# Hybrid mixer block: delta-rule recurrence, convolution branches and gated feed-forward network

A Trainium2 kernel in Tile, and a series of changes to it. Each change is traced through the code, then its result is given.

The kernel normalises 1024 rows of width 1024, transposes them into `hT` as high and low float32r parts, and forms each projection with three matmuls per 128-row block. Projections, low-rank paths and convolution branches store into the DRAM tiles `mixd`, `sgd` and `ycat`. Eight `Unit` objects, four head pairs by two halves of 512 tokens, run the recurrence in chunks of 64; `weave` interleaves `s3` of one unit with `s4` and `s6` of the previous unit and `s1` and `s2` of the next, and `fill` adds projection work between steps. The output projection, residual, gated feed-forward blocks and final normalisation follow. Semaphores are generated from tracked reads and writes, and each tag in `RING` gives the number of slots that its tiles share.

## The inputs

The reference program's inputs, by name, type and shape:

~~~text
x: float32 [1, 1024, 1024]
w_in: float32 [1, 1024, 2816]
mu_rkv: float32 [1, 1536]
mu_wag: float32 [1, 3, 1024]
w0: float32 [1, 512]
w1: float32 [1, 1024, 64]
w2: float32 [1, 64, 512]
a0: float32 [1, 512]
a1: float32 [1, 1024, 64]
a2: float32 [1, 64, 512]
g1: float32 [1, 1024, 128]
g2: float32 [1, 128, 512]
k_k: float32 [1, 512]
k_a: float32 [1, 512]
r_k: float32 [1, 8, 64]
lnx_g: float32 [1, 512]
lnx_b: float32 [1, 512]
sc_conv_w: float32 [1, 3, 256]
cf_conv_w: float32 [1, 31, 256]
cf_conv_b: float32 [1, 256]
cf_ln_g: float32 [1, 256]
cf_ln_b: float32 [1, 256]
w_o: float32 [1, 1024, 1024]
w_gate: float32 [1, 1024, 2816]
w_up: float32 [1, 1024, 2816]
w_down: float32 [1, 2816, 1024]
pre_mix_g: float32 [1, 1024]
post_mix_g: float32 [1, 1024]
pre_ffn_g: float32 [1, 1024]
post_ffn_g: float32 [1, 1024]
~~~

## The kernel

This version passes the check below.

~~~python
import math
from contextlib import ExitStack
import concourse.bass as bass
import concourse.tile as tile
from concourse import mybir
from concourse._compat import with_exitstack
F32 = mybir.dt.float32
F32R = mybir.dt.float32r
AF = mybir.ActivationFunctionType
ALU = mybir.AluOpType
AX = mybir.AxisListType
PSUM = bass.MemoryType.PSUM
DRAM = bass.MemoryType.DRAM
T = 1024
D = 1024
H = 512
NH = T // H
KT = D // 128
HID = 2816
NHID = HID // 128
KAP = math.exp(-0.5)
C_ID, C_TRI, C_BONES, C_CEN, C_LN = 0, 128, 256, 384, 512
C_MSTR, C_MINC, C_MOFF, C_I64, C_TT0, C_BIND, C_BM, C_MSEL = 640, 704, 768, 832, 896, 1152, 1154, 1156
C_N = 1158
FILL = 0.45
WB = 4
LOW = 0
V_MU, V_A0, V_KK, V_KA, V_RK, V_LG, V_LB = 0, 12, 16, 20, 24, 28, 32
V_SC, V_CFW, V_CFB, V_CFG, V_CFLB, V_PRE, V_PREF, V_WAG = 36, 42, 104, 106, 108, 110, 118, 126
V_N = 150
@with_exitstack
def tile_hymba_trunk(ctx, tc, x, w_in, vecs, w_l, w2a, a2, g2, w_o, w_gate, w_up, w_down,
                     gains, consts, out):
    nc = tc.nc
    te, ve, sc, gp, sy = nc.tensor, nc.vector, nc.scalar, nc.gpsimd, nc.sync
    cp = ctx.enter_context(tc.tile_pool(name="const", bufs=1))
    dr = ctx.enter_context(tc.tile_pool(name="scratch", bufs=1, space=DRAM))
    tp = ctx.enter_context(tc.tile_pool(name="acts", bufs=2))
    wp = ctx.enter_context(tc.tile_pool(name="weights", bufs=2))
    mp = ctx.enter_context(tc.tile_pool(name="work", bufs=1))
    sp = ctx.enter_context(tc.tile_pool(name="small", bufs=3))
    pA = ctx.enter_context(tc.tile_pool(name="pA", bufs=2, space=PSUM))
    pB = ctx.enter_context(tc.tile_pool(name="pB", bufs=4, space=PSUM))
    pS = ctx.enter_context(tc.tile_pool(name="pS", bufs=1, space=PSUM))
    cst = cp.tile([128, C_N], F32, name="cst")
    sy.dma_start(out=cst, in_=consts)
    vec = cp.tile([128, V_N], F32, name="vec")
    sy.dma_start(out=vec, in_=vecs)
    neg_half = cp.tile([128, 1], F32, name="neg_half")
    gp.memset(neg_half, -0.5)
    ident = cst[:, C_ID:C_ID + 128]
    def v1(col):
        return vec[:, col:col + 1]
    RING = {"e": 4, "ez": 4, "ld": 5, "am": 3, "AT": 1, "bv": 3, "sh": 2,  "RT": 3, "Vtok": 3, "Lo": 2, "Atok": 2,
            "Td": 1, "Nb": 1, "ZA": 4, "AKB": 2, "KB": 1, "Mg": 1, "yz": 1, "QM": 1, "Ac": 1, "Tc": 1, "tm": 1, "TT": 2}
    def wt(name, tag, shape, dtype=F32):
        return mp.tile(shape, dtype, name=name, tag=tag, bufs=RING[tag])
    ycat = dr.tile([D, T], F32, name="ycat")
    x1d = dr.tile([T, D], F32, name="x1d")
    mixd = [[[dr.tile([128, H], F32, name=f"mix{g}_{p}_{h}") for h in range(NH)] for p in range(4)] for g in range(5)]
    sgd = [dr.tile([H, 512], F32, name=f"sgd{h}") for h in range(NH)]
    def split(raw, hi, lo):
        sc.copy(hi, raw)
        ve.tensor_tensor(out=lo, in0=raw, in1=hi.bitcast(F32), op=ALU.subtract)
    def wsplit(raw, shape):
        hi = wp.tile(shape, F32R, name="whi", tag="whi", bufs=WB)
        lo = wp.tile(shape, F32R, name="wlo", tag="wlo", bufs=WB)
        split(raw, hi, lo)
        return hi, lo
    def weight(src):
        parts = []
        with tc.high_priority():
            for q in range(2):
                raw = wp.tile([128, 4, 128], F32, name="wraw", tag="wraw", bufs=3)
                sy.dma_start(out=raw, in_=src[:, 4 * q:4 * q + 4, :])
                parts.append(wsplit(raw, [128, 4, 128]))
        return parts
    def mm_unit(ps, w, act, stop=True):
        for k in range(KT):
            hi, lo = w[k // 4]
            mm3(ps, hi[:, k % 4, :], lo[:, k % 4, :], act[:, 0, k, :], act[:, 1, k, :], k == 0, stop and k == KT - 1)
            yield 0.65
    def mm3(ps, lhi, llo, rhi, rlo, start, stop):
        te.matmul(ps, lhsT=lhi, rhs=rhi, start=start, stop=False)
        te.matmul(ps, lhsT=lhi, rhs=rlo, start=False, stop=False)
        te.matmul(ps, lhsT=llo, rhs=rhi, start=False, stop=stop)
    def rsqrt_rows(pool, ssq, n, name):
        var = pool.tile([128, 1], F32, name=name + "v", tag="rsv")
        ve.tensor_scalar(out=var, in0=ssq, scalar1=1.0 / n, scalar2=1e-6, op0=ALU.mult, op1=ALU.add)
        rs = pool.tile([128, 1], F32, name=name + "r", tag="rsr")
        gp.tensor_tensor(out=rs, in0=var, in1=neg_half, op=ALU.pow)
        return rs
    def transpose_split(rows, gcol, hi, lo):
        for k in range(KT):
            pt = pB.tile([128, H], F32, name="pt", tag="b")
            for j in range(4):
                te.transpose(pt[:, j * 128:(j + 1) * 128], rows[j][:, k * 128:(k + 1) * 128], ident)
            sc.activation(hi[:, k, :], pt, AF.Copy, scale=v1(gcol + k))
            ve.scalar_tensor_tensor(out=lo[:, k, :], in0=pt, scalar=v1(gcol + k), in1=hi[:, k, :].bitcast(F32),
                                    op0=ALU.mult, op1=ALU.subtract)
    hT = []
    for h in range(NH):
        rows = []
        for j in range(4):
            t0 = h * H + j * 128
            xt = wt("xt", ("KB", "Mg", "QM")[(4 * h + j) % 3], [128, D])
            sy.dma_start(out=xt, in_=x[t0:t0 + 128, :])
            xs = wt("xs", "ZA" if h == 0 else ("AKB", "AKB", "yz", "QM")[j], [128, D])
            ssq = sp.tile([128, 1], F32, name="ssq", tag="ssq")
            sc.activation(xs, xt, AF.Square, accum_out=ssq)
            rs = rsqrt_rows(sp, ssq, D, "xn")
            ve.tensor_scalar(out=xs, in0=xt, scalar1=rs, scalar2=None, op0=ALU.mult)
            rows.append(xs)
        hh = tp.tile([128, 2, KT, H], F32R, name="hT", tag="T")
        transpose_split(rows, V_PRE, hh[:, 0], hh[:, 1])
        hT.append(hh)
    def t2(name, tag="e", w=H):
        return wt(name, tag, [128, w])
    def yz(name, shape):
        return wt(name, "yz", shape)
    def pb(name):
        return pB.tile([128, H], F32, name=name, tag="b")
    omu = mp.tile([128, 12], F32, name="omu")
    ve.tensor_scalar(out=omu, in0=vec[:, V_MU:V_MU + 12], scalar1=-1.0, scalar2=1.0, op0=ALU.mult, op1=ALU.add)
    oka = mp.tile([128, 4], F32, name="oka")
    ve.tensor_scalar(out=oka, in0=vec[:, V_KA:V_KA + 4], scalar1=-1.0, scalar2=1.0, op0=ALU.mult, op1=ALU.add)
    def unit(w, h, name, box):
        ps = pA.tile([128, H], F32, name=name, tag="a")
        yield from mm_unit(ps, w, hT[h])
        box.append(ps)
    def shift_tile(name, prev, n, tag="sh"):
        t = t2(name, tag, H + n)
        if prev is None:
            gp.memset(t[:, 0:n], 0.0)
        else:
            gp.tensor_copy(out=t[:, 0:n], in_=prev[:, H:H + n])
        return t
    def row_rstd(sqs, rhs, nrhs, scale, eps, name, floor=False, tag="e"):
        pn = pS.tile([128, 4, nrhs], F32, name=name + "p", tag="s")
        for j in range(4):
            for q, sq in enumerate(sqs):
                te.matmul(pn[:, j, :], lhsT=sq[:, j * 128:(j + 1) * 128], rhs=rhs,
                          start=(q == 0), stop=(q == len(sqs) - 1))
        va = sp.tile([128, 4, nrhs], F32, name=name + "v", tag="va")
        if floor:
            ve.tensor_scalar(out=va, in0=pn, scalar1=eps, scalar2=None, op0=ALU.max)
        else:
            ve.tensor_scalar(out=va, in0=pn, scalar1=scale, scalar2=eps, op0=ALU.mult, op1=ALU.add)
        rs = sp.tile([128, 4, nrhs], F32, name=name + "r", tag="rs")
        gp.tensor_tensor(out=rs, in0=va, in1=neg_half.unsqueeze(2).to_broadcast([128, 4, nrhs]), op=ALU.pow)
        rx = t2(name + "x", tag)
        gp.tensor_copy(out=rx.rearrange("p (j q c) -> p j q c", j=4, q=nrhs),
                       in_=rs.unsqueeze(3).to_broadcast([128, 4, nrhs, 128 // nrhs]))
        return rx
    def bcast_rows(rx, name):
        pr = pb(name)
        for j in range(4):
            te.transpose(pr[:, j * 128:(j + 1) * 128], rx[:, j * 128:(j + 1) * 128], ident)
        return pr
    cfa = [[None, None], [None, None]]
    def cf_group(i):
        vals = []
        wv = weight(w_in[18 + i])
        for h in range(NH):
            box = []
            yield from unit(wv, h, "pv", box)
            t = t2("cfv", "am")
            sc.copy(t, box[0])
            vals.append(t)
        wg = weight(w_in[20 + i])
        u = None
        for h in range(NH):
            box = []
            yield from unit(wg, h, "pg", box)
            sg = t2("cfs")
            sc.activation(sg, box[0], AF.Sigmoid)
            prev = u
            u = mp.tile([128, H + 30], F32, name="cfu", tag=("ZA", "AKB")[i], bufs=RING[("ZA", "AKB")[i]])
            if prev is None:
                gp.memset(u[:, 0:30], 0.0)
            else:
                gp.tensor_copy(out=u[:, 0:30], in_=prev[:, H:H + 30])
            ve.tensor_tensor(out=u[:, 30:], in0=vals[h], in1=sg, op=ALU.mult)
            taps.append(cf_taps(i, h, u))
    def cf_taps(i, h, u):
        acc = t2("cfa", "ld")
        ve.tensor_scalar(out=acc, in0=u[:, 0:H], scalar1=v1(V_CFW + i * 31), scalar2=v1(V_CFB + i),
                         op0=ALU.mult, op1=ALU.add)
        for q in range(1, 31):
            ve.scalar_tensor_tensor(out=acc, in0=u[:, q:q + H], scalar=v1(V_CFW + i * 31 + q), in1=acc,
                                    op0=ALU.mult, op1=ALU.add)
            yield
        cfa[i][h] = acc
    taps = []
    def tap():
        while taps:
            if next(taps[0], 1) is None:
                return
            taps.pop(0)
    def cf_units():
        for i in range(2):
            yield from cf_group(i)
    def cf_norm(h):
        pm = pb("cfm")
        for i in range(2):
            te.matmul(pm, lhsT=cst[:, C_LN:C_LN + 128], rhs=cfa[i][h], start=(i == 0), stop=(i == 1))
        sqs = []
        for i in range(2):
            xc = cfa[i][h]
            ve.tensor_tensor(out=xc, in0=xc, in1=pm, op=ALU.subtract)
            sq = t2("cfq")
            sc.activation(sq, xc, AF.Square)
            sqs.append(sq)
        pr = bcast_rows(row_rstd(sqs, cst[:, C_LN:C_LN + 2], 2, 1.0, 1e-5, "cfr"), "cfb")
        for i in range(2):
            xc = cfa[i][h]
            ve.tensor_tensor(out=xc, in0=xc, in1=pr, op=ALU.mult)
            z = t2("cfz")
            sc.activation(z, xc, AF.Identity, scale=v1(V_CFG + i), bias=v1(V_CFLB + i))
            s = t2("cfg")
            sc.activation(s, xc, AF.Sigmoid, scale=v1(V_CFG + i), bias=v1(V_CFLB + i))
            gp.tensor_tensor(out=z, in0=z, in1=s, op=ALU.mult)
            sy.dma_start(out=ycat[768 + i * 128:896 + i * 128, h * H:(h + 1) * H], in_=z)
    def lora():
        w2s = wt("w2s", "AT", [65, 512])
        sy.dma_start(out=w2s, in_=w2a)
        a2s = wt("a2s", "Td", [128, 512])
        sy.dma_start(out=a2s[64:128, :], in_=a2)
        g2s = wt("g2s", "Lo", [128, 512])
        sy.dma_start(out=g2s, in_=g2)
        for j in range(2):
            raw = wt("lraw", "yz", [128, KT, 128])
            sy.dma_start(out=raw, in_=w_l[j])
            wb = wt("lwb", "Mg", [128, KT, 128])
            wag = vec[:, V_WAG:V_WAG + 24].rearrange("p (m k) -> p m k", m=3)
            parts = [(0, 0, 64), (1, 64, 128)] if j == 0 else [(2, 0, 128)]
            for m, a, b in parts:
                gp.tensor_tensor(out=wb[:, :, a:b], in0=raw[:, :, a:b],
                                 in1=wag[:, m, :].unsqueeze(2).to_broadcast([128, KT, b - a]), op=ALU.mult)
            wa = raw
            gp.tensor_tensor(out=wa, in0=raw, in1=wb, op=ALU.subtract)
            sh = []
            for src in (wb, wa):
                ws = [wsplit(src[:, 4 * q:4 * q + 4, :], [128, 4, 128]) for q in range(2)]
                for h in range(NH):
                    box = []
                    yield from unit(ws, h, "pl", box)
                    if src is wb:
                        t = shift_tile("lsh", sh[0] if h else None, 1, "ez")
                        sc.copy(t[:, 1:H + 1], box[0])
                        sh.append(t)
                        continue
                    z = t2("lz", "am")
                    ve.tensor_tensor(out=z, in0=box[0], in1=sh[h][:, 0:H], op=ALU.add)
                    if j == 0:
                        zw = wt("zw", "am", [65, H])
                        gp.memset(zw[64:65, :], 1.0)
                        sc.activation(zw[0:64, :], z[0:64, :], AF.Tanh)
                        for q in range(4):
                            pw = pb("pw")
                            te.matmul(pw, lhsT=zw[:, q * 128:(q + 1) * 128], rhs=w2s, start=True, stop=True)
                            o = t2("sgo", "ez")
                            sc.activation(o, pw, AF.Sigmoid)
                            gp.dma_start(out=sgd[h][q * 128:(q + 1) * 128, :], in_=o)
                        for p in range(4):
                            pa_ = pb("pa_")
                            te.matmul(pa_, lhsT=a2s[64:128, p * 128:(p + 1) * 128], rhs=z[64:128, :],
                                      start=True, stop=True)
                            o = t2("ao", "ez")
                            sc.activation(o, pa_, AF.Sigmoid, bias=v1(V_A0 + p))
                            gp.dma_start(out=mixd[3][p][h], in_=o)
                    else:
                        sc.activation(z, z, AF.Sigmoid)
                        for p in range(4):
                            pg = pb("pg")
                            te.matmul(pg, lhsT=g2s[:, p * 128:(p + 1) * 128], rhs=z, start=True, stop=True)
                            o = t2("go", "ez")
                            sc.copy(o, pg)
                            gp.dma_start(out=mixd[4][p][h], in_=o)
    def rkv_units(p):
        for g in (1, 0, 2):
            w = weight(w_in[g * 4 + p])
            prev = None
            col = g * 4 + p
            for h in range(NH):
                box = []
                yield from unit(w, h, "prkv", box)
                raw = shift_tile("prw", prev, 1)
                prev = raw
                sc.copy(raw[:, 1:H + 1], box[0])
                t = t2("pm", "am")
                sc.activation(t, box[0], AF.Copy, scale=omu[:, col:col + 1])
                m = t2("m", "am")
                ve.scalar_tensor_tensor(out=m, in0=raw[:, 0:H], scalar=v1(V_MU + col), in1=t,
                                        op0=ALU.mult, op1=ALU.add)
                gp.dma_start(out=mixd[g][p][h], in_=m)
                yield 0.65
    def sc_units(i):
        cv = []
        w = weight(w_in[14 + i])
        for h in range(NH):
            box = []
            yield from unit(w, h, "psc", box)
            cc = t2("scc", "am")
            sc.copy(cc, box[0])
            cv.append(cc)
        w = weight(w_in[16 + i])
        u = None
        for h in range(NH):
            box = []
            yield from unit(w, h, "psu", box)
            u = shift_tile("scu", u, 2)
            ve.tensor_tensor(out=u[:, 2:H + 2], in0=box[0], in1=cv[h], op=ALU.mult)
            acc = cv[h]
            wc = V_SC + i * 3
            ve.tensor_scalar(out=acc, in0=u[:, 0:H], scalar1=v1(wc), scalar2=None, op0=ALU.mult)
            for q in (1, 2):
                ve.scalar_tensor_tensor(out=acc, in0=u[:, q:q + H], scalar=v1(wc + q), in1=acc,
                                        op0=ALU.mult, op1=ALU.add)
        w = weight(w_in[12 + i])
        for h in range(NH):
            box = []
            yield from unit(w, h, "psb", box)
            ve.tensor_tensor(out=cv[h], in0=box[0], in1=cv[h], op=ALU.mult)
            sy.dma_start(out=ycat[512 + i * 128:640 + i * 128, h * H:(h + 1) * H], in_=cv[h])
    state = {}
    hs = [slice(0, 64), slice(64, 128)]
    mstr = cst[:, C_MSTR:C_MSTR + 64].unsqueeze(1).unsqueeze(1).to_broadcast([128, 4, 2, 64])
    minc = cst[:, C_MINC:C_MINC + 64].unsqueeze(1).unsqueeze(1).to_broadcast([128, 4, 2, 64])
    def tt4(j):
        return slice(j * 128, (j + 1) * 128)
    def c64(t):
        return t.rearrange("p (c t) -> p c t", t=64)
    class Unit:
        def __init__(self, p, h):
            self.p, self.h = p, h
            self.pc = slice(p * 128, (p + 1) * 128)
        def ld(self, name, src, tag="ld"):
            t = t2(name, tag)
            sy.dma_start(out=t, in_=src)
            return t
        def s0(self):
            p, h = self.p, self.h
            self.sg = t2("sg", "ld")
            sy.dma_start(out=self.sg.rearrange("p (j c) -> p j c", j=4),
                         in_=sgd[h].rearrange("(j p) c -> p j c", p=128)[:, :, self.pc])
            self.k = self.ld("k", mixd[1][p][h])
            self.a = self.ld("a", mixd[3][p][h])
            self.r = self.ld("r", mixd[0][p][h])
            self.v = self.ld("v", mixd[2][p][h])
        def s1(self):
            p, h = self.p, self.h
            sg, k, a, r, v = self.sg, self.k, self.a, self.r, self.v
            RT = self.RT = t2("RT", "RT")
            pcu = pb("pcu")
            for j in range(4):
                te.matmul(pcu[:, tt4(j)], lhsT=sg[:, tt4(j)], rhs=cst[:, C_TRI:C_TRI + 128],
                          start=True, stop=True)
            sq = t2("sq")
            sc.activation(sq, k, AF.Square, scale=v1(V_KK + p))
            E = self.E = sp.tile([128, 8, 65], F32, name="E", tag="E", bufs=1)
            gp.memset(E[:, :, 0:1], 1.0)
            sc.activation(E[:, :, 1:65], pcu.rearrange("p (c t) -> p c t", t=64), AF.Exp, scale=-KAP)
            En = t2("En")
            sc.activation(En, pcu, AF.Exp, scale=KAP)
            yield 2.0
            rx = row_rstd([sq], cst[:, C_BIND:C_BIND + 2], 2, 1.0, 1e-24, "kn", floor=True)
            t1 = t2("t1")
            sc.activation(t1, a, AF.Identity, scale=v1(V_KA + p), bias=oka[:, p:p + 1])
            kp = t1
            gp.tensor_tensor(out=kp, in0=k, in1=t1, op=ALU.mult)
            ve.tensor_tensor(out=c64(RT), in0=c64(r), in1=E[:, :, 1:65], op=ALU.mult)
            yield 2.0
            KB = self.KB = wt("KB", "KB", [128, 2, H])
            ve.tensor_tensor(out=KB[:, 0, :], in0=kp, in1=En, op=ALU.mult)
            bn = t2("bn")
            ve.scalar_tensor_tensor(out=bn, in0=r, scalar=v1(V_RK + p), in1=kp, op0=ALU.mult, op1=ALU.mult)
            Pc = self.Pc = sp.tile([128, 8], F32, name="Pc", tag="Pc")
            gp.tensor_copy(out=Pc, in_=E[:, :, 64])
            yield 3.0
            prn = bcast_rows(rx, "prn")
            kk = t2("kk")
            ve.scalar_tensor_tensor(out=kk, in0=k, scalar=v1(V_KK + p), in1=prn, op0=ALU.mult, op1=ALU.mult)
            pbn = pb("pbn")
            te.matmul(pbn, lhsT=cst[:, C_BONES:C_BONES + 128], rhs=bn, start=True, stop=True)
            AT = self.AT = t2("AT", "AT")
            ve.scalar_tensor_tensor(out=c64(AT), in0=c64(kk), scalar=-1.0, in1=E[:, :, 0:64],
                                    op0=ALU.mult, op1=ALU.mult)
            gp.tensor_tensor(out=kk, in0=kk, in1=a, op=ALU.mult)
            ve.tensor_tensor(out=KB[:, 1, :], in0=kk, in1=En, op=ALU.mult)
            bv = self.bv = t2("bv", "bv")
            ve.tensor_tensor(out=bv, in0=pbn, in1=v, op=ALU.mult)
            Vtok = self.Vtok = wt("Vtok", "Vtok", [128, 4, 2, 64])
            pt = pb("ptv")
            for q in range(4):
                te.matmul(pt[:, tt4(q)], lhsT=v[:, tt4(q)], rhs=cst[:, C_CEN:C_CEN + 128], start=True, stop=True)
            sc.copy(Vtok.rearrange("p a b c -> p (a b c)"), pt)
            yield 1.0
        def s2(self):
            AT, KB, RT = self.AT, self.KB, self.RT
            AKB = self.AKB = wt("AKB", "AKB", [128, 2, 4, 2, 64])
            pss = [pb("pab"), pb("pab")]
            for c in range(8):
                for jh in range(2):
                    te.matmul(pss[jh][hs[c % 2], (c // 2) * 128:(c // 2 + 1) * 128],
                              lhsT=AT[hs[jh], c * 64:(c + 1) * 64],
                              rhs=KB[hs[jh], :, c * 64:(c + 1) * 64], start=True, stop=True)
            for jh in range(2):
                ve.tensor_tensor(out=AKB[:, jh], in0=pss[jh].rearrange("p (a b c) -> p a b c", a=4, b=2), in1=mstr,
                                 op=ALU.mult)
            yield 0
            Ac = wt("Ac", "Ac", [128, 8, 32])
            Ac2 = wt("Ac2", "Tc", [128, 8, 32])
            AB = AKB.rearrange("p j c q s -> p (j c) q s")[:, :, 1, :]
            ms = lambda b: cst[:, C_MSEL + b:C_MSEL + b + 1].unsqueeze(2).to_broadcast([128, 8, 32])
            gp.tensor_tensor(out=Ac, in0=AB[:, :, 0:32], in1=ms(0), op=ALU.mult)
            gp.tensor_tensor(out=Ac2, in0=AB[:, :, 32:64], in1=ms(1), op=ALU.mult)
            gp.tensor_tensor(out=Ac, in0=Ac, in1=Ac2, op=ALU.add)
            Mg = self.Mg = wt("Mg", "Mg", [128, 32, 32])
            ve.transpose(out=Mg.rearrange("p t s -> p s t"),
                         in_=Ac.rearrange("p n s -> p s n").unsqueeze(3).to_broadcast([128, 32, 8, 4]))
            gp.memset(Mg.rearrange("p t s -> p (t s)")[:, 0:1024:33], 1.0)
            TT = self.TT = wt("TT", "TT", [128, 8, 32])
            gp.tensor_copy(out=TT.rearrange("p a b -> p (a b)"), in_=cst[:, C_TT0:C_TT0 + 256])
            yield 0
            LT = self.LT = wt("LT", "Lo", [128, 2, 4, 64])
            gp.memset(LT[:, :, :, 0:32], 0.0)
            pss = [pb("plt"), pb("plt")]
            for c in range(8):
                for jh in range(2):
                    te.matmul(pss[jh][hs[c % 2], (c // 2) * 32:(c // 2 + 1) * 32],
                              lhsT=KB[hs[jh], 1, c * 64:(c + 1) * 64],
                              rhs=AT[hs[jh], c * 64 + 32:(c + 1) * 64], start=True, stop=True)
            for jh in range(2):
                sc.copy(LT[:, jh, :, 32:64], pss[jh][:, 0:128].rearrange("p (a b) -> p a b", a=4))
            ZA = self.ZA = [wt("ZA", "ZA", [128, 4, 2, 128]) for _ in range(2)]
            pss = [pb("prb"), pb("prb")]
            for c in range(8):
                for z in range(2):
                    o = (c // 2) * 128 + z * 64
                    for jh in range(2):
                        te.matmul(pss[jh][hs[c % 2], o:o + 64], lhsT=KB[hs[jh], 1 - z, c * 64:(c + 1) * 64],
                                  rhs=RT[hs[jh], c * 64:(c + 1) * 64], start=True, stop=True)
            for jh in range(2):
                ve.tensor_tensor(out=ZA[jh][:, :, :, 0:64], in0=pss[jh].rearrange("p (a b c) -> p a b c", a=4, b=2),
                                 in1=minc, op=ALU.mult)
            yield 0
            Atok = self.Atok = wt("Atok", "Atok", [128, 4, 2, 64])
            pt = pb("pta")
            for q in range(4):
                te.transpose(pt[:, tt4(q)], AT[:, tt4(q)], ident)
            sc.copy(Atok.rearrange("p a b c -> p (a b c)"), pt)
            for z, src in ((0, 1), (1, 0)):
                pt = pb("ptz")
                for q in range(4):
                    te.transpose(pt[:, tt4(q)], KB[:, src, tt4(q)], ident)
                pv = pt.rearrange("p (a b c) -> p a b c", a=4, b=2)
                for jh in range(2):
                    sc.copy(ZA[jh][:, :, z, 64:128], pv[:, :, jh, :])
            yield 0
        def s3(self):
            Mg, TT = self.Mg, self.TT
            tm = wt("tm", "tm", [128, 8, 32])
            for t in range(1, 32):
                ni = t // 4 + 1
                ve.tensor_tensor(out=tm[:, 0:ni, 0:t + 1], in0=TT[:, 0:ni, 0:t + 1],
                                 in1=Mg[:, t, 0:t + 1].unsqueeze(1).to_broadcast([128, ni, t + 1]), op=ALU.mult)
                ve.tensor_reduce(out=TT[:, 0:ni, t:t + 1], in_=tm[:, 0:ni, 0:t + 1], axis=AX.X, op=ALU.add)
                if t % 2 == 0:
                    yield 1.0
            Tc = wt("Tc", "Tc", [128, 8, 32])
            ve.transpose(out=Tc.rearrange("p n (i q) -> p i n q", q=4), in_=TT.rearrange("p a b -> p (a b)"))
            Td = self.Td = wt("Td", "Td", [128, 2, 4, 64])
            gp.tensor_tensor(out=Td.rearrange("p j c (b s) -> p (j c) b s", b=2),
                             in0=Tc.unsqueeze(2).to_broadcast([128, 8, 2, 32]),
                             in1=cst[:, C_MSEL:C_MSEL + 2].unsqueeze(1).unsqueeze(3).to_broadcast([128, 8, 2, 32]),
                             op=ALU.mult)
            yield 3.0
        def apply(self, lhs, rhs, name, group=False):
            res = []
            for jh in range(2):
                ps = pb(name)
                for c in range(8):
                    te.matmul(ps[hs[c % 2], (c // 2) * 128:(c // 2 + 1) * 128],
                              lhsT=lhs(jh, c // 2, hs[c % 2]), rhs=rhs(jh, c // 2, hs[c % 2]),
                              start=not group or c < 2, stop=True, skip_group_check=group)
                res.append(ps.rearrange("p (a b) -> p a b", a=4))
            return res
        def s4(self):
            Td, ZA, LT, AKB, RT, Atok, Vtok = self.Td, self.ZA, self.LT, self.AKB, self.RT, self.Atok, self.Vtok
            pss = [pb("plu"), pb("plu")]
            for jh in range(2):
                for c in range(8):
                    te.matmul(pss[jh][hs[c % 2], (c // 2) * 32:(c // 2 + 1) * 32], lhsT=LT[hs[c % 2], jh, c // 2, :],
                              rhs=Td[hs[c % 2], jh, c // 2, 0:32], start=True, stop=True)
            for jh in range(2):
                gp.memset(LT[:, jh, :, 32:64], 0.0)
                sc.copy(LT[:, jh, :, 0:32], pss[jh][:, 0:128].rearrange("p (a b) -> p a b", a=4))
            yield 0.6
            Z = yz("Z", [128, 2, 4, 128])
            res = self.apply(lambda j, c, s: Td[s, j, c, :], lambda j, c, s: ZA[j][s, c, 0, :], "pz", True)
            for jh, ps in enumerate(res):
                sc.copy(Z[:, jh], ps)
            yield 1.3
            for jh, ps in enumerate(res):
                for c in range(8):
                    te.matmul(ps[hs[c % 2], c // 2, :], lhsT=LT[hs[c % 2], jh, c // 2, :],
                              rhs=Z[hs[c % 2], jh, c // 2, :], start=False, stop=True, skip_group_check=True)
                sc.copy(Z[:, jh], ps)
            yield 1.3
            for jh, ps in enumerate(self.apply(lambda j, c, s: AKB[s, j, c, 0, :],
                                               lambda j, c, s: Z[s, j, c, :], "ppk")):
                ve.tensor_tensor(out=ZA[jh][:, :, 1, :], in0=ps, in1=ZA[jh][:, :, 1, :], op=ALU.add)
            yield 0.6
            QM = self.QM = wt("QM", "QM", [128, 2, 4, 2, 64])
            i64 = cst[:, C_I64:C_I64 + 64].unsqueeze(1).to_broadcast([128, 4, 64])
            rt = RT.rearrange("p (a b c) -> p a b c", a=4, b=2)
            pss = [pb("pqm"), pb("pqm")]
            for q in range(4):
                for jh in range(2):
                    for c2 in range(2):
                        te.matmul(pss[c2][hs[jh], tt4(q)], lhsT=Atok[hs[c2], q, jh, :], rhs=Z[hs[c2], jh, q, :],
                                  start=True, stop=True)
            for c2 in range(2):
                pv = pss[c2].rearrange("p (a b c) -> p a b c", a=4, b=2)
                ve.tensor_tensor(out=QM[:, c2, :, 0, :], in0=pv[:, :, 0, :], in1=rt[:, :, c2, :], op=ALU.add)
                ve.tensor_tensor(out=QM[:, c2, :, 1, :], in0=pv[:, :, 1, :], in1=i64, op=ALU.add)
            yield 1.3
            yield 1.3
            Nb = self.Nb = wt("Nb", "Nb", [128, 4, 2, 64])
            Yb = self.Yb = t2("Yb", "ez")
            for c2 in range(2):
                ps = pb("pny")
                for q in range(4):
                    for jh in range(2):
                        te.matmul(ps[hs[jh], q * 64:(q + 1) * 64], lhsT=ZA[jh][hs[c2], q, 1, 64:128],
                                  rhs=Vtok[hs[c2], q, jh, :], start=True, stop=True)
                        te.matmul(ps[hs[jh], 256 + q * 64:256 + (q + 1) * 64], lhsT=Vtok[hs[c2], q, jh, :],
                                  rhs=ZA[jh][hs[c2], q, 1, 0:64], start=True, stop=True)
                sc.copy(Nb[:, :, c2, :], ps[:, 0:256].rearrange("p (a b) -> p a b", a=4))
                sc.copy(Yb.rearrange("p (a b c) -> p a b c", a=4, b=2)[:, :, c2, :],
                        ps[:, 256:512].rearrange("p (a b) -> p a b", a=4))
            yield 1.3
        def s6(self):
            p, h, QM, Pc, Nb = self.p, self.h, self.QM, self.Pc, self.Nb
            if h == 0:
                S = sp.tile([128, 64], F32, name="S", tag="S", bufs=2)
                gp.memset(S, 0.0)
            else:
                S = state[p]
            pya = pS.tile([128, H], F32, name="pya", tag="ya", bufs=1)
            for c in range(8):
                q = c // 2
                yc = slice(c * 64, (c + 1) * 64)
                ps = pS.tile([128, 64], F32, name="pst", tag="s", bufs=1)
                for jh in range(2):
                    te.matmul(ps[hs[jh], :], lhsT=cst[hs[jh], C_I64:C_I64 + 64], rhs=Nb[hs[jh], q, c % 2, :],
                              start=True, stop=False)
                for jh in range(2):
                    te.matmul(ps[hs[jh], :], lhsT=QM[hs[jh], c % 2, q, 1, :], rhs=S[hs[jh], :],
                              start=False, stop=True)
                Sn = sp.tile([128, 64], F32, name="S", tag="S", bufs=2)
                sc.activation(Sn, ps, AF.Copy, scale=Pc[:, c:c + 1])
                for jh in range(2):
                    te.matmul(pya[hs[jh], yc], lhsT=S[hs[jh], :], rhs=QM[hs[jh], c % 2, q, 0, :],
                              start=True, stop=True)
                S = Sn
                yield 0.65
            state[p] = S
            y = t2("y", "ez")
            ve.tensor_tensor(out=y, in0=pya, in1=self.Yb, op=ALU.add)
            g = self.ld("g", mixd[4][p][h], "ez")
            sq2 = t2("sq2", "ez")
            sc.activation(sq2, y, AF.Square)
            yield 1.3
            rx = row_rstd([sq2], cst[:, C_BIND:C_BIND + 2], 2, 1.0 / 64, 64e-5, "gn", tag="ez")
            yield 3.0
            prs = bcast_rows(rx, "prs")
            ve.tensor_tensor(out=y, in0=y, in1=prs, op=ALU.mult)
            ve.scalar_tensor_tensor(out=y, in0=y, scalar=v1(V_LG + p), in1=self.bv, op0=ALU.mult, op1=ALU.add)
            ve.scalar_tensor_tensor(out=y, in0=y, scalar=v1(V_LB + p), in1=g, op0=ALU.add, op1=ALU.mult)
            sy.dma_start(out=ycat[self.pc, h * H:(h + 1) * H], in_=y)
            yield 0
    def drain(g):
        for _ in g:
            pass
    done = [0]
    def filler_gen():
        for p in range(1, 4):
            yield from rkv_units(p)
            done[0] = p
        for i in range(2):
            yield from sc_units(i)
    def low(g):
        while True:
            with tc.high_priority(offset=-LOW):
                c = next(g, None)
            if c is None:
                return
            yield c
    filler = low(filler_gen())
    debt = [0.0]
    def fill(x):
        debt[0] += x * FILL
        while debt[0] > 0:
            c = next(filler, None)
            if c is None:
                debt[0] = 0.0
                return
            debt[0] -= c
    def need_rkv(p):
        while done[0] < p and next(filler, None) is not None:
            pass
    def weave(*gens):
        live = list(gens)
        while live:
            for g in list(live):
                c = next(g, None)
                if c is None:
                    live.remove(g)
                elif c:
                    fill(c)
    def drain_taps(g):
        for _ in g:
            tap()
    drain_taps(cf_units())
    drain_taps(lora())
    drain_taps(rkv_units(0))
    while taps:
        tap()
    for h in range(NH):
        cf_norm(h)
    units = [Unit(p, h) for p in range(4) for h in range(NH)]
    units[0].s0()
    weave(units[0].s1())
    def chain(*gens):
        for g in gens:
            yield from g
    drain(units[0].s2())
    for n, u in enumerate(units):
        gens = [u.s3()]
        if n:
            gens.append(chain(units[n - 1].s4(), units[n - 1].s6()))
        if n + 1 < len(units):
            nx = units[n + 1]
            need_rkv(nx.p)
            nx.s0()
            gens.append(chain(nx.s1(), nx.s2()))
        weave(*gens)
    weave(chain(units[-1].s4(), units[-1].s6()))
    drain(filler)
    gain = []
    for i, tag in ((0, "QM"), (1, "yz")):
        g = wt("gain", tag, [128, D])
        gp.dma_start(out=g, in_=gains[i:i + 1, :].to_broadcast([128, D]))
        gain.append(g)
    KORD = [4, 5, 6, 7, 0, 1, 2, 3]
    def load_y(h):
        yy = tp.tile([128, 2, KT, H], F32R, name="yT", tag="T")
        for k in KORD:
            raw = wp.tile([128, H], F32, name="wraw", tag="wraw", bufs=3)
            sy.dma_start(out=raw, in_=ycat[k * 128:(k + 1) * 128, h * H:(h + 1) * H])
            split(raw, yy[:, 0, k, :], yy[:, 1, k, :])
        return yy
    WO = ["ld"] * 5 + ["e"] * 4 + ["am"] * 3 + ["RT"] * 3 + ["bv"] * 3 + ["Vtok"] * 3 + ["Lo"] * 2 + ["AT"] + \
        ["Atok"] * 2 + ["ez"] * 4 + ["Td"] + ["sh"] * 2
    wo = {}
    def load_wo(dh):
        for k in KORD:
            raw = wp.tile([128, H], F32, name="wraw", tag="wraw", bufs=3)
            sy.dma_start(out=raw, in_=w_o[k * 128:(k + 1) * 128, dh * H:(dh + 1) * H])
            hi = wt("wohi", WO.pop(0), [128, H], F32R)
            lo = wt("wolo", WO.pop(0), [128, H], F32R)
            split(raw, hi, lo)
            wo[k, dh] = (hi, lo)
    yT = [load_y(0)]
    load_wo(0)
    load_wo(1)
    yT.append(load_y(1))
    hT2 = []
    for h in range(NH):
        rows = []
        for j in range(4):
            t0 = h * H + j * 128
            pms = []
            x1 = wt("x1", "AKB", [128, D])
            ssq = sp.tile([128, 2], F32, name="ssm", tag="ssm")
            pp, tg = ((pA, "a"), (pB, "b"))[j % 2]
            for dh in range(2):
                pm = pp.tile([128, H], F32, name="pmx", tag=tg)
                ds = slice(dh * H, (dh + 1) * H)
                for k in KORD:
                    mm3(pm, yT[h][:, 0, k, j * 128:(j + 1) * 128], yT[h][:, 1, k, j * 128:(j + 1) * 128],
                        wo[k, dh][0], wo[k, dh][1], k == KORD[0], k == KORD[-1])
                sc.activation(x1[:, ds], pm, AF.Square, accum_out=ssq[:, dh:dh + 1])
                pms.append(pm)
            ss = sp.tile([128, 1], F32, name="ss1", tag="ss1")
            ve.tensor_tensor(out=ss, in0=ssq[:, 0:1], in1=ssq[:, 1:2], op=ALU.add)
            rs = rsqrt_rows(sp, ss, D, "mx")
            xt = wt("xt", ("KB", "Mg")[j % 2], [128, D])
            sy.dma_start(out=xt, in_=x[t0:t0 + 128, :])
            for dh in range(2):
                ds = slice(dh * H, (dh + 1) * H)
                ve.scalar_tensor_tensor(out=x1[:, ds], in0=pms[dh], scalar=rs, in1=gain[0][:, ds],
                                        op0=ALU.mult, op1=ALU.mult)
            gp.tensor_tensor(out=x1, in0=x1, in1=xt, op=ALU.add)
            sy.dma_start(out=x1d[t0:t0 + 128, :], in_=x1)
            xs = wt("xs", "ZA", [128, D])
            ss2 = sp.tile([128, 1], F32, name="ss2", tag="ss2")
            sc.activation(xs, x1, AF.Square, accum_out=ss2)
            rs2 = rsqrt_rows(sp, ss2, D, "x1")
            ve.tensor_scalar(out=xs, in0=x1, scalar1=rs2, scalar2=None, op0=ALU.mult)
            rows.append(xs)
        hh = tp.tile([128, 2, KT, H], F32R, name="h2T", tag="T")
        transpose_split(rows, V_PREF, hh[:, 0], hh[:, 1])
        hT2.append(hh)
    ACC = (["ld"] * 5 + ["e"] * 4 + ["ez"] * 4 + ["Lo"] * 2 + ["sh"])
    acc = {}
    for i in range(8):
        for dh in range(2):
            acc[i, dh] = wt("acc", ACC[2 * i + dh], [128, H])
    FT = ["ZA"] * 4 + ["AKB"] * 2 + ["KB", "Mg"]
    XT = ["RT"] * 3 + ["Atok"] * 2 + ["Td", "AT"]
    DW = {"dhi": "bv", "dlo": "Vtok"}
    nf = 0
    for hb in range(NHID // 2):
        fs = []
        for j in range(2):
            wg = weight(w_gate[hb * 2 + j])
            wu = weight(w_up[hb * 2 + j])
            ss = []
            def gate(h):
                pg = pA.tile([128, H], F32, name="pg", tag="a")
                for _ in mm_unit(pg, wg, hT2[h]):
                    pass
                s = wt("s", "am", [128, H])
                sc.activation(s, pg, AF.Sigmoid)
                ve.tensor_tensor(out=s, in0=pg, in1=s, op=ALU.mult)
                ss.append(s)
            def up(h):
                s = ss[h]
                pu = pA.tile([128, H], F32, name="pu", tag="a")
                for _ in mm_unit(pu, wu, hT2[h]):
                    pass
                ve.tensor_tensor(out=s, in0=pu, in1=s, op=ALU.mult)
                f = wt("f", FT[len(fs) + 4 * (hb % 2)], [128, 2, H], F32R)
                split(s, f[:, 0, :], f[:, 1, :])
                fs.append(f)
            if hb == 0 and j == 0:
                order = ((gate, 0), (up, 0), (gate, 1), (up, 1))
            else:
                order = ((gate, 0), (gate, 1), (up, 0), (up, 1))
            for fn, h in order:
                fn(h)
        last = hb == NHID // 2 - 1
        wd = {}
        for dh in range(2):
            for j in range(2):
                with tc.high_priority():
                    raw = wp.tile([128, H], F32, name="wraw", tag="wraw", bufs=3)
                    r0 = (hb * 2 + j) * 128
                    sy.dma_start(out=raw, in_=w_down[r0:r0 + 128, dh * H:(dh + 1) * H])
                    if last:
                        wd[j, dh] = wsplit(raw, [128, H])
                    else:
                        hi = wt("dhi", "bv", [128, H], F32R)
                        lo = wt("dlo", "Vtok", [128, H], F32R)
                        split(raw, hi, lo)
                        wd[j, dh] = (hi, lo)
        def down(i, dh):
            h, jj = i // 4, i % 4
            pd = pB.tile([128, H], F32, name="pd", tag="b")
            for j in range(2):
                f = fs[j * 2 + h]
                mm3(pd, f[:, 0, jj * 128:(jj + 1) * 128], f[:, 1, jj * 128:(jj + 1) * 128],
                    wd[j, dh][0], wd[j, dh][1], j == 0, j == 1)
            a = acc[i, dh]
            if hb == 0:
                sc.copy(a, pd)
            else:
                ve.tensor_tensor(out=a, in0=pd, in1=a, op=ALU.add)
        if not last:
            for dh in range(2):
                for i in range(8):
                    down(i, dh)
            continue
        for i in range(8):
            ssq = sp.tile([128, 2], F32, name="ssm", tag="ssm")
            xts = []
            for dh in range(2):
                ds = slice(dh * H, (dh + 1) * H)
                xt = wt("xt", XT[(2 * i + dh) % len(XT)], [128, H])
                sy.dma_start(out=xt, in_=x1d[i * 128:(i + 1) * 128, ds])
                xts.append(xt)
                down(i, dh)
                junk = wt("junk", "am", [128, H])
                sc.activation(junk, acc[i, dh], AF.Square, accum_out=ssq[:, dh:dh + 1])
            ss = sp.tile([128, 1], F32, name="ss1", tag="ss1")
            ve.tensor_tensor(out=ss, in0=ssq[:, 0:1], in1=ssq[:, 1:2], op=ALU.add)
            rs = rsqrt_rows(sp, ss, D, "fo")
            for dh in range(2):
                ds = slice(dh * H, (dh + 1) * H)
                a = acc[i, dh]
                ve.scalar_tensor_tensor(out=a, in0=a, scalar=rs, in1=gain[1][:, ds], op0=ALU.mult, op1=ALU.mult)
                (ve if i == 7 and dh else gp).tensor_tensor(out=a, in0=a, in1=xts[dh], op=ALU.add)
                sy.dma_start(out=out[i * 128:(i + 1) * 128, ds], in_=a)
def _constants(np):
    c = np.zeros((128, C_N), np.float32)
    p = np.arange(128)
    blk = p[:, None] // 64 == p[None, :] // 64
    c[:, C_ID:C_ID + 128] = np.eye(128)
    c[:, C_TRI:C_TRI + 128] = blk & (p[:, None] <= p[None, :])
    c[:, C_BONES:C_BONES + 128] = blk
    c[:, C_CEN:C_CEN + 128] = np.eye(128) - blk / 64.0
    c[:, C_LN:C_LN + 128] = 1.0 / 256
    q = p % 64
    s = np.arange(64)
    c[:, C_MSTR:C_MSTR + 64] = s[None, :] < q[:, None]
    c[:, C_MINC:C_MINC + 64] = q[:, None] <= s[None, :]
    c[:, C_MOFF:C_MOFF + 64] = (q[:, None] >= 32) & (s[None, :] < 32)
    c[:, C_I64:C_I64 + 64] = q[:, None] == s[None, :]
    i = np.arange(256)
    c[:, C_TT0:C_TT0 + 256] = (i[None, :] % 32) == (4 * (i[None, :] // 32) + (p[:, None] % 4))
    c[:, C_BIND:C_BIND + 2] = (p[:, None] // 64) == np.arange(2)[None, :]
    c[:, C_MSEL:C_MSEL + 2] = (q[:, None] // 32) == np.arange(2)[None, :]
    return c
def kernel(**inputs):
    import numpy as np
    import concourse.bacc as _bacc
    import concourse.tile as _tile
    from concourse import mybir as _mybir
    from concourse.bass_utils import run_bass_kernel_spmd as _run
    g = {k: np.asarray(v) for k, v in inputs.items()}
    def cols(a):
        a = np.asarray(a).reshape(-1, a.shape[-1] // 128, 128)
        return a.transpose(2, 0, 1).reshape(128, -1)
    def colblocks(w):
        n = w.shape[1] // 128
        return np.ascontiguousarray(w.reshape(KT, 128, n, 128).transpose(2, 1, 0, 3))
    vecs = np.concatenate(
        [cols(g["mu_rkv"]), cols(g["a0"]), cols(g["k_k"]), cols(g["k_a"]), cols(g["r_k"].reshape(1, 512)),
         cols(g["lnx_g"]), cols(g["lnx_b"]),
         g["sc_conv_w"][0].reshape(3, 2, 128).transpose(2, 1, 0).reshape(128, 6),
         g["cf_conv_w"][0].reshape(31, 2, 128).transpose(2, 1, 0).reshape(128, 62),
         cols(g["cf_conv_b"]), cols(g["cf_ln_g"]), cols(g["cf_ln_b"]), cols(g["pre_mix_g"]), cols(g["pre_ffn_g"]),
         cols(g["mu_wag"][0])], axis=1)
    feeds = [
        ("x", g["x"][0]), ("w_in", colblocks(g["w_in"][0])), ("vecs", vecs),
        ("w_l", colblocks(np.concatenate([g["w1"][0], g["a1"][0], g["g1"][0]], axis=1))),
        ("w2a", np.concatenate([g["w2"][0], g["w0"]], axis=0)), ("a2", g["a2"][0]), ("g2", g["g2"][0]),
        ("w_o", g["w_o"][0]), ("w_gate", colblocks(g["w_gate"][0])), ("w_up", colblocks(g["w_up"][0])),
        ("w_down", g["w_down"][0]), ("gains", np.concatenate([g["post_mix_g"], g["post_ffn_g"]], axis=0)),
        ("consts", _constants(np)),
    ]
    nc = _bacc.Bacc("TRN2", target_bir_lowering=False, num_devices=1)
    arrays, args = {}, []
    for name, a in feeds:
        a = np.ascontiguousarray(a)
        arrays[f"in_{name}"] = a
        args.append(nc.dram_tensor(f"in_{name}", a.shape, _mybir.dt.from_np(a.dtype), kind="ExternalInput").ap())
    args.append(nc.dram_tensor("out_0", (T, D), F32, kind="ExternalOutput").ap())
    with _tile.TileContext(nc) as tc:
        tile_hymba_trunk(tc, *args)
    r = _run(nc, [arrays], core_ids=[0])
    return r.results[0]["out_0"].reshape(1, T, D)
~~~

## The check

Each version is built for the chip and then run in the instruction-level simulator with its race detector on. The run must end, and the outputs must be finite and agree with the reference within bounds. A version can fail by a data race (a PSUM bank conflict among them), a semaphore race, a deadlock, NaN or inf, wrong values, a read of memory that it has not written, or a refusal by the build. The simulator fills memory that was never written with NaN and refuses most reads of bytes that still belong to an earlier tile. Tile gives a tile its slot at its first write; tiles of one tag take their slots in the order in which the code first writes them, while other ready work may be reordered; a deadlock over slots is found when the kernel is built.

## Change 1, to the kernel above

~~~diff
--- before.py
+++ after.py
@@ -22,9 +22,9 @@
 C_ID, C_TRI, C_BONES, C_CEN, C_LN = 0, 128, 256, 384, 512
 C_MSTR, C_MINC, C_MOFF, C_I64, C_TT0, C_BIND, C_BM, C_MSEL = 640, 704, 768, 832, 896, 1152, 1154, 1156
 C_N = 1158
-FILL = 0.45
+FILL = 1.0
 WB = 4
-LOW = 0
+LOW = 100000
 V_MU, V_A0, V_KK, V_KA, V_RK, V_LG, V_LB = 0, 12, 16, 20, 24, 28, 32
 V_SC, V_CFW, V_CFB, V_CFG, V_CFLB, V_PRE, V_PREF, V_WAG = 36, 42, 104, 106, 108, 110, 118, 126
 V_N = 150
@@ -423,16 +423,9 @@
             TT = self.TT = wt("TT", "TT", [128, 8, 32])
             gp.tensor_copy(out=TT.rearrange("p a b -> p (a b)"), in_=cst[:, C_TT0:C_TT0 + 256])
             yield 0
-            LT = self.LT = wt("LT", "Lo", [128, 2, 4, 64])
-            gp.memset(LT[:, :, :, 0:32], 0.0)
-            pss = [pb("plt"), pb("plt")]
-            for c in range(8):
-                for jh in range(2):
-                    te.matmul(pss[jh][hs[c % 2], (c // 2) * 32:(c // 2 + 1) * 32],
-                              lhsT=KB[hs[jh], 1, c * 64:(c + 1) * 64],
-                              rhs=AT[hs[jh], c * 64 + 32:(c + 1) * 64], start=True, stop=True)
-            for jh in range(2):
-                sc.copy(LT[:, jh, :, 32:64], pss[jh][:, 0:128].rearrange("p (a b) -> p a b", a=4))
+            Lo = self.Lo = wt("Lo", "Lo", [128, 2, 4, 64])
+            gp.tensor_tensor(out=Lo.rearrange("p j c s -> p (j c) s"), in0=AB,
+                             in1=cst[:, C_MOFF:C_MOFF + 64].unsqueeze(1).to_broadcast([128, 8, 64]), op=ALU.mult)
             ZA = self.ZA = [wt("ZA", "ZA", [128, 4, 2, 128]) for _ in range(2)]
             pss = [pb("prb"), pb("prb")]
             for c in range(8):
@@ -476,36 +469,30 @@
                              in1=cst[:, C_MSEL:C_MSEL + 2].unsqueeze(1).unsqueeze(3).to_broadcast([128, 8, 2, 32]),
                              op=ALU.mult)
             yield 3.0
-        def apply(self, lhs, rhs, name, group=False):
+        def apply(self, lhs, rhs, name):
             res = []
             for jh in range(2):
                 ps = pb(name)
                 for c in range(8):
                     te.matmul(ps[hs[c % 2], (c // 2) * 128:(c // 2 + 1) * 128],
                               lhsT=lhs(jh, c // 2, hs[c % 2]), rhs=rhs(jh, c // 2, hs[c % 2]),
-                              start=not group or c < 2, stop=True, skip_group_check=group)
+                              start=True, stop=True)
                 res.append(ps.rearrange("p (a b) -> p a b", a=4))
             return res
         def s4(self):
-            Td, ZA, LT, AKB, RT, Atok, Vtok = self.Td, self.ZA, self.LT, self.AKB, self.RT, self.Atok, self.Vtok
-            pss = [pb("plu"), pb("plu")]
-            for jh in range(2):
-                for c in range(8):
-                    te.matmul(pss[jh][hs[c % 2], (c // 2) * 32:(c // 2 + 1) * 32], lhsT=LT[hs[c % 2], jh, c // 2, :],
-                              rhs=Td[hs[c % 2], jh, c // 2, 0:32], start=True, stop=True)
-            for jh in range(2):
-                gp.memset(LT[:, jh, :, 32:64], 0.0)
-                sc.copy(LT[:, jh, :, 0:32], pss[jh][:, 0:128].rearrange("p (a b) -> p a b", a=4))
-            yield 0.6
+            Td, ZA, Lo, AKB, RT, Atok, Vtok = self.Td, self.ZA, self.Lo, self.AKB, self.RT, self.Atok, self.Vtok
+            Y1 = yz("Y1", [128, 2, 4, 128])
+            for jh, ps in enumerate(self.apply(lambda j, c, s: Td[s, j, c, :],
+                                               lambda j, c, s: ZA[j][s, c, 0, :], "py1")):
+                sc.copy(Y1[:, jh], ps)
+            yield 1.3
+            for jh, ps in enumerate(self.apply(lambda j, c, s: Lo[s, j, c, :],
+                                               lambda j, c, s: Y1[s, j, c, :], "pz2")):
+                ve.tensor_tensor(out=ZA[jh][:, :, 0, :], in0=ps, in1=ZA[jh][:, :, 0, :], op=ALU.add)
+            yield 1.3
             Z = yz("Z", [128, 2, 4, 128])
-            res = self.apply(lambda j, c, s: Td[s, j, c, :], lambda j, c, s: ZA[j][s, c, 0, :], "pz", True)
-            for jh, ps in enumerate(res):
-                sc.copy(Z[:, jh], ps)
-            yield 1.3
-            for jh, ps in enumerate(res):
-                for c in range(8):
-                    te.matmul(ps[hs[c % 2], c // 2, :], lhsT=LT[hs[c % 2], jh, c // 2, :],
-                              rhs=Z[hs[c % 2], jh, c // 2, :], start=False, stop=True, skip_group_check=True)
+            for jh, ps in enumerate(self.apply(lambda j, c, s: Td[s, j, c, :],
+                                               lambda j, c, s: ZA[j][s, c, 0, :], "pz")):
                 sc.copy(Z[:, jh], ps)
             yield 1.3
             for jh, ps in enumerate(self.apply(lambda j, c, s: AKB[s, j, c, 0, :],
~~~

The LT matmuls and the accumulating two-pass "pz" product give way to a masked copy Lo of AB and a block solve through Y1, ZA and Z, and FILL becomes 1.0 and LOW 100000. Two things are to be checked: whether Y1 is fully read before Z takes the single "yz" slot, and whether filler instructions issued under the lowered priority leave every slot and mixd tile obtainable by the units.

`Y1` and `Z` share tag "yz", whose count in `RING` is 1. The second `apply` call in `s4` issues all sixteen "pz2" matmuls, the only readers of `Y1`, before it returns. The "pz" matmuls read `Td` and the updated `ZA`, and `sc.copy(Z[:, jh], ps)` is the first write of `Z`, so no reader of `Y1` waits for `Z`. `C_MOFF` keeps rows 32–63 and columns 0–31 of `AB`, so "pz2" carries solved rows 32–63 into rows 0–31, and the second `Td` product completes the same solve.

Filler takes tags "sh", "am", "wraw", "whi", "wlo" and "a"; `Unit` methods take none of these, and filler reads nothing that a unit makes. Low priority therefore delays filler without tying up a unit's slot. `need_rkv(nx.p)` stands before `nx.s0()`, and `done[0] = p` executes only after `rkv_units(p)` ends, so every `mixd` store precedes its load. Of two "Lo" slots, unit n−1 finishes with its own in its second weave step, and unit n+1 first writes in the seventh.

Verdict: it passes the check.

Result: the version passed the check.

## Change 2, to the kernel above

~~~diff
--- before.py
+++ after.py
@@ -591,17 +591,11 @@
             done[0] = p
         for i in range(2):
             yield from sc_units(i)
-    def low(g):
-        while True:
-            with tc.high_priority(offset=-LOW):
-                c = next(g, None)
-            if c is None:
-                return
-            yield c
-    filler = low(filler_gen())
+    filler = filler_gen()
+    rate = [0.0]
     debt = [0.0]
     def fill(x):
-        debt[0] += x * FILL
+        debt[0] += x * rate[0]
         while debt[0] > 0:
             c = next(filler, None)
             if c is None:
~~~

The low() wrapper around filler_gen() is removed, and fill() scales its debt by rate[0], initialised to 0.0, instead of by FILL. Two things are to be checked: whether need_rkv issues all of a unit's rkv_units work before that unit's s0 loads from mixd, and whether drain(filler) issues the remaining sc_units writes to ycat before load_y reads them.

With `rate[0]` at 0.0, `debt[0]` stays 0.0 and `while debt[0] > 0` never runs, so `fill` issues nothing. `need_rkv` does not use the rate: it loops on `done[0] < p and next(filler, None) is not None`. Every filler yield is 0.65, so None means exhaustion only, and `done[0] = p` executes after `yield from rkv_units(p)` has ended. All six stores to `mixd[g][p][h]` for a pair are thus issued before `nx.s0()` loads them. Pair 0 and the tiles from `lora` are issued earlier by `drain_taps`. Filler's tags ("sh", "am", "wraw", "whi", "wlo", "a") appear in no `Unit` method, so moving filler between weaves takes no unit's slot.

`need_rkv(3)` stops inside the first matmul group of `sc_units(0)`. `drain(filler)` then iterates to the end and issues the four stores to `ycat` rows 512–767. `yT = [load_y(0)]` and `load_y(1)` stand after it, and their reads of the tracked tile `ycat` wait for the stores that they overlap. The name `low` has no remaining use.

Verdict: it passes the check.

Result: the version passed the check.

## Change 3, to the kernel above

~~~diff
--- before.py
+++ after.py
@@ -483,7 +483,7 @@
                 for c in range(8):
                     te.matmul(ps[hs[c % 2], (c // 2) * 128:(c // 2 + 1) * 128],
                               lhsT=lhs(jh, c // 2, hs[c % 2]), rhs=rhs(jh, c // 2, hs[c % 2]),
-                              start=not group or c < 2, stop=True, skip_group_check=group)
+                              start=True, stop=True)
                 res.append(ps.rearrange("p (a b) -> p a b", a=4))
             return res
         def s4(self):
~~~

In apply, every matmul now has start=True and no skip_group_check argument, whatever the value of group. Two things are to be checked: whether all eight column blocks of each "pz" bank still have their has_written bits set when the start=False LT matmuls in s4 add to them, and whether the "ppk" call gets the same flags and result as before.

Each "pz" tile is 512 fp32 per partition, one 2 KiB bank. Block `c` writes partitions `hs[c % 2]` and 128 columns from `(c // 2) * 128`. The PSUM page of the Trainium skill says that a first-flag matmul clears has_written bits over the whole bank on the quadrants it writes, leaving data alone. On partitions 0–63 the starts come in order c = 0, 2, 4, 6, so at the end only columns 384–511 have set bits; c = 1, 3, 5, 7 do likewise on 64–127. The first `sc.copy(Z[:, jh], ps)` still reads correct data.

The `start=False` matmuls with `LT` then find clear bits for c = 0 to 5 and overwrite instead of adding. Columns 32–63 of `LT` are zero, so rows 32–63 of those chunks become 0 and rows 0–31 keep only the correction.

The "ppk" call leaves `group` False, so its starts were already True, and nothing accumulates into its banks later. It is unchanged in flags, but its `Z` operand is wrong for six of eight chunks, and `QM`, `ZA` and `out` inherit that.

Verdict: it gives wrong values.

Result: the version gave wrong values.

~~~text
output 0 (1, 1024, 1024): relative error 9.636e-02 (under 2e-2 is asked for); farthest at (0, 691, 18): 0.7868156433105469 for 2.339024543762207
~~~

## Change 4, to the kernel above

~~~diff
--- before.py
+++ after.py
@@ -183,7 +183,7 @@
             ve.tensor_tensor(out=u[:, 30:], in0=vals[h], in1=sg, op=ALU.mult)
             taps.append(cf_taps(i, h, u))
     def cf_taps(i, h, u):
-        acc = t2("cfa", "ld")
+        acc = t2("cfa", ("Vtok", "bv")[i])
         ve.tensor_scalar(out=acc, in0=u[:, 0:H], scalar1=v1(V_CFW + i * 31), scalar2=v1(V_CFB + i),
                          op0=ALU.mult, op1=ALU.add)
         for q in range(1, 31):
~~~

The convolution accumulators in cf_taps take their slots from tag "Vtok" for i = 0 and tag "bv" for i = 1, instead of from "ld". Two things are to be checked: whether the accumulators of each tag fit its RING count and the [128, H] shape, and whether cfa stays intact until cf_norm's last read, before Unit.s1 first writes its Vtok and bv tiles.

`cf_group` appends four generators: `cf_taps(0, 0)`, `(0, 1)`, `(1, 0)` and `(1, 1)`. Each makes one accumulator, so "Vtok" receives two tiles and "bv" two, against three slots each in `RING`. A [128, H] tile has 512 fp32 per partition, exactly the 4 × 2 × 64 of the later `Vtok` tile and the width of `bv`. Between the accumulators' first writes and the units, `cf_group`, `lora`, `rkv_units` and `cf_norm` use other `RING` tags: "am", "e", "ez", "sh", "AT", "Td", "Lo", "yz", "Mg", "ZA" and "AKB". No third claim arises.

All four generators are exhausted by the end of `while taps: tap()`, so every `cfa[i][h]` is set before `cf_norm`. The last accesses are the two `sc.activation` reads of `xc`, for both `i`, in `cf_norm(0)` and `cf_norm(1)`. Both calls stand before `units[0].s1()`. Unit 0 can take the third slot of each tag without touching an accumulator, and a slot holding one is released only after all its accessors. Units 1 and 2 reuse those slots with no reader of `cfa` remaining behind them.

Verdict: it passes the check.

Result: the version passed the check.

## Change 5, on top of change 1

~~~diff
--- before.py
+++ after.py
@@ -22,9 +22,9 @@
 C_ID, C_TRI, C_BONES, C_CEN, C_LN = 0, 128, 256, 384, 512
 C_MSTR, C_MINC, C_MOFF, C_I64, C_TT0, C_BIND, C_BM, C_MSEL = 640, 704, 768, 832, 896, 1152, 1154, 1156
 C_N = 1158
-FILL = 1.0
+FILL = 0.45
 WB = 4
-LOW = 100000
+LOW = 0
 V_MU, V_A0, V_KK, V_KA, V_RK, V_LG, V_LB = 0, 12, 16, 20, 24, 28, 32
 V_SC, V_CFW, V_CFB, V_CFG, V_CFLB, V_PRE, V_PREF, V_WAG = 36, 42, 104, 106, 108, 110, 118, 126
 V_N = 150
~~~

FILL returns from 1.0 to 0.45 and LOW from 100000 to 0, while the Lo, Y1 and Z solve stays as it is. Two things are to be checked: whether need_rkv and drain(filler) still issue all filler work ahead of its readers at the slower rate, and whether filler and unit instructions at equal priority can always obtain their slots, the single "yz" slot included.

`FILL` is read only in `fill`. `need_rkv` calls `next(filler, None)` until `done[0]` reaches the pair, whatever debt has accumulated. Filler has 3 × 54 + 2 × 48 = 258 yields of 0.65, none of them None, and `done[0] = p` executes after `rkv_units(p)` has issued its six `mixd` stores. The call stands before `nx.s0()`, so loads follow stores in code. After the last weave `drain(filler)` runs to exhaustion, which puts all four `sc_units` stores to `ycat` ahead of `load_y(0)`.

`offset=-LOW` is now 0, so filler competes at the ordinary priority. It takes tags "sh", "am", "wraw", "whi", "wlo" and "a", and no `Unit` method names one of them; filler also reads no tile that a unit makes, so neither side can hold a slot that the other waits for. The "yz" slot serves one `s4` per weave: `Y1` is written, "pz2" reads it, `Z` is first written after that, and "pqm" reads `Z` last. The next `Y1` comes in a later weave, and the "yz" `gain` tile comes after all of them.

Verdict: it passes the check.

Result: the version passed the check.

## Change 6, on top of change 1

~~~diff
--- before.py
+++ after.py
@@ -51,8 +51,8 @@
     ident = cst[:, C_ID:C_ID + 128]
     def v1(col):
         return vec[:, col:col + 1]
-    RING = {"e": 4, "ez": 4, "ld": 5, "am": 3, "AT": 1, "bv": 3, "sh": 2,  "RT": 3, "Vtok": 3, "Lo": 2, "Atok": 2,
-            "Td": 1, "Nb": 1, "ZA": 4, "AKB": 2, "KB": 1, "Mg": 1, "yz": 1, "QM": 1, "Ac": 1, "Tc": 1, "tm": 1, "TT": 2}
+    RING = {"e": 4, "ez": 4, "ld": 5, "am": 3, "AT": 1, "bv": 3, "sh": 2, "RT": 3, "Vtok": 3, "Lo": 2, "Atok": 2,
+            "Td": 1, "ZA": 4, "AKB": 2, "KB": 1, "Mg": 1, "yz": 1, "QM": 1, "Ac": 1, "Ac2": 1, "Tc": 1, "tm": 1, "TT": 2}
     def wt(name, tag, shape, dtype=F32):
         return mp.tile(shape, dtype, name=name, tag=tag, bufs=RING[tag])
     ycat = dr.tile([D, T], F32, name="ycat")
@@ -514,48 +514,37 @@
                 ve.tensor_tensor(out=QM[:, c2, :, 1, :], in0=pv[:, :, 1, :], in1=i64, op=ALU.add)
             yield 1.3
             yield 1.3
-            Nb = self.Nb = wt("Nb", "Nb", [128, 4, 2, 64])
-            Yb = self.Yb = t2("Yb", "ez")
-            for c2 in range(2):
-                ps = pb("pny")
-                for q in range(4):
-                    for jh in range(2):
-                        te.matmul(ps[hs[jh], q * 64:(q + 1) * 64], lhsT=ZA[jh][hs[c2], q, 1, 64:128],
-                                  rhs=Vtok[hs[c2], q, jh, :], start=True, stop=True)
-                        te.matmul(ps[hs[jh], 256 + q * 64:256 + (q + 1) * 64], lhsT=Vtok[hs[c2], q, jh, :],
-                                  rhs=ZA[jh][hs[c2], q, 1, 0:64], start=True, stop=True)
-                sc.copy(Nb[:, :, c2, :], ps[:, 0:256].rearrange("p (a b) -> p a b", a=4))
-                sc.copy(Yb.rearrange("p (a b c) -> p a b c", a=4, b=2)[:, :, c2, :],
-                        ps[:, 256:512].rearrange("p (a b) -> p a b", a=4))
-            yield 1.3
         def s6(self):
-            p, h, QM, Pc, Nb = self.p, self.h, self.QM, self.Pc, self.Nb
+            p, h, QM, Pc, ZA, Vtok = self.p, self.h, self.QM, self.Pc, self.ZA, self.Vtok
             if h == 0:
-                S = sp.tile([128, 64], F32, name="S", tag="S", bufs=2)
+                S = sp.tile([128, 64], F32, name="S", tag="S", bufs=4)
                 gp.memset(S, 0.0)
             else:
                 S = state[p]
             pya = pS.tile([128, H], F32, name="pya", tag="ya", bufs=1)
             for c in range(8):
-                q = c // 2
+                q, cs = c // 2, hs[c % 2]
                 yc = slice(c * 64, (c + 1) * 64)
                 ps = pS.tile([128, 64], F32, name="pst", tag="s", bufs=1)
                 for jh in range(2):
-                    te.matmul(ps[hs[jh], :], lhsT=cst[hs[jh], C_I64:C_I64 + 64], rhs=Nb[hs[jh], q, c % 2, :],
+                    te.matmul(ps[hs[jh], :], lhsT=ZA[jh][cs, q, 1, 64:128], rhs=Vtok[cs, q, jh, :],
                               start=True, stop=False)
                 for jh in range(2):
                     te.matmul(ps[hs[jh], :], lhsT=QM[hs[jh], c % 2, q, 1, :], rhs=S[hs[jh], :],
                               start=False, stop=True)
-                Sn = sp.tile([128, 64], F32, name="S", tag="S", bufs=2)
+                Sn = sp.tile([128, 64], F32, name="S", tag="S", bufs=4)
                 sc.activation(Sn, ps, AF.Copy, scale=Pc[:, c:c + 1])
                 for jh in range(2):
                     te.matmul(pya[hs[jh], yc], lhsT=S[hs[jh], :], rhs=QM[hs[jh], c % 2, q, 0, :],
-                              start=True, stop=True)
+                              start=True, stop=False)
+                for jh in range(2):
+                    te.matmul(pya[hs[jh], yc], lhsT=Vtok[cs, q, jh, :], rhs=ZA[jh][cs, q, 1, 0:64],
+                              start=False, stop=True)
                 S = Sn
                 yield 0.65
             state[p] = S
             y = t2("y", "ez")
-            ve.tensor_tensor(out=y, in0=pya, in1=self.Yb, op=ALU.add)
+            sc.copy(y, pya)
             g = self.ld("g", mixd[4][p][h], "ez")
             sq2 = t2("sq2", "ez")
             sc.activation(sq2, y, AF.Square)
~~~

Nb and Yb are dropped, and s6 computes their products directly from ZA and Vtok, accumulating into pst and pya, with S given four slots. Two things are to be checked: whether ZA's four slots and Vtok's three can serve the next unit's s1 and s2 while s6 still reads them, and whether each start=True in pst and pya leaves every unfinished sum's has_written bits set.

In a weave, units n−1 and n hold two `ZA` tiles each, all four slots. Unit n+1 first writes `ZA` in its seventh step, when `s6` of unit n−1 has issued only c = 0. Its reads for c = 1 to 7 need `QM`, `S`, `Vtok` and `pst`, nothing from unit n+1's `ZA`, so they can go ahead and release the slots. `Vtok` has three slots for three units. No circle forms.

Each `start=True` pair covers separate quadrants, and each chunk's sum in `pya` ends before the next start, so the bits hold. The row tiles do not. For c = 0, jh = 1, `lhsT=ZA[jh][cs, q, 1, 64:128]` starts at partition 0, while `lhsT=QM[hs[jh], c % 2, q, 1, :]` starts at 64. Both write `pst` partitions 64–127. The TensorE page of the Trainium skill lets different row tiles run concurrently, and its PSUM page makes such writes, when of one tiling mode, to one bank and quadrant a collision unless software synchronises them. Both are TensorE instructions with no other engine's access to `pst` between them, and no wait separates these two. `pya` repeats the fault with `S[hs[jh], :]` against `Vtok[cs, q, jh, :]`, later in the chunk, so `pst` is met first.

Verdict: it fails with a data race.

Result: the version failed with a data race.

~~~text
PsumBankConflict: PSUM bank conflict (core 0): PE WRITE(pst_2449) and the earlier PE WRITE(pst_2449) both use PSUM bank 6, partitions 64-95, and nothing orders them: the earlier instruction is PE instruction #1092 and engine PE is only synchronized with PE instructions through #1073. PSUM collision: two Tensor Engine matmuls from different row tiles (stationary operands at SBUF partitions 0 and 64, tiling mode 64x64) write the same PSUM bank quadrant (partitions 64-127 and 64-127) without ordering. The PE array runs different row tiles of one tiling mode concurrently; on trn2 this is NRT error 1004 (PSUM_COLLISION) at 4 or more fp32 columns per matmul and silently wrong sums at 1-2 columns. Order the two with a semaphore wait, or put them on different banks. (neuron-cc's scheduler fences such pairs, in a pass concourse does not run; Tile serializes the accesses to each PSUM bank.)
[cut]
~~~
